# A change to a kernel

A Trainium2 kernel in Tile. Each change is traced through the code before it is run; then its result is given, and at the end why.

## The inputs

From the reference program:

~~~python
D_MODEL = 1024
BATCH = 1
SEQ = 1024
DEPTH = 1
CHUNK = 64
Q_BLOCK = 128
SB_HEADS = 8
SB_HEAD_DIM = 64
SB_WIDTH = SB_HEADS * SB_HEAD_DIM
HG_HEADS = 4
HG_HEAD_DIM = 128
HG_WIDTH = HG_HEADS * HG_HEAD_DIM
N_BRANCH = 2
D_FF = 4 * D_MODEL
IN_COLS = 3 * SB_WIDTH + 4 * HG_WIDTH + N_BRANCH * D_MODEL
EPS = 1e-6
kernel_name = "hybrid_stickbreak_hgrn2_gated_merge"
_drawn_inputs = setup_inputs
def setup_inputs(seed: int = 0) -> dict:
    key = jax.random.key(seed)
    ks = jax.random.split(key, 14)
    f32 = jnp.float32
    def nrm(k, shape, fan_in):
        return jax.random.normal(k, shape, f32) * (fan_in ** -0.5)
    return {
        "x": jax.random.normal(ks[0], (BATCH, SEQ, D_MODEL), f32),
        "norm1_g": 1.0 + 0.05 * jax.random.normal(ks[1], (DEPTH, D_MODEL), f32),
        "w_in": nrm(ks[2], (DEPTH, D_MODEL, IN_COLS), D_MODEL),
        "b_gate": 0.05 * jax.random.normal(ks[3], (DEPTH, N_BRANCH * D_MODEL), f32),
        "lb_logits": 0.5 * jax.random.normal(ks[4], (DEPTH + 1, HG_WIDTH), f32),
        "hg_norm_g": 1.0 + 0.05 * jax.random.normal(ks[5], (DEPTH, HG_WIDTH), f32),
        "w_o_sb": nrm(ks[6], (DEPTH, SB_WIDTH, D_MODEL), SB_WIDTH),
        "w_o_hg": nrm(ks[7], (DEPTH, HG_WIDTH, D_MODEL), HG_WIDTH),
        "w_out": nrm(ks[8], (DEPTH, D_MODEL, D_MODEL), D_MODEL),
        "norm2_g": 1.0 + 0.05 * jax.random.normal(ks[9], (DEPTH, D_MODEL), f32),
        "w_ff1": nrm(ks[10], (DEPTH, D_MODEL, D_FF), D_MODEL),
        "w_ff2": nrm(ks[11], (DEPTH, D_FF, D_MODEL), D_FF),
        "final_g": 1.0 + 0.05 * jax.random.normal(ks[12], (D_MODEL,), f32),
    }
def setup_inputs(seed=0):
    import zlib
    import numpy as np
    out = dict(_drawn_inputs(seed))
    spreads = {}
    factors = {'b_gate': 6.422, 'lb_logits': 2.921, 'hg_norm_g': 3.533}
    for name, (base, spread) in spreads.items():
        noise = np.random.default_rng([zlib.crc32(name.encode()), seed]).standard_normal(out[name].shape)
        drawn = base * np.exp(spread * noise) if base else spread * noise
        out[name] = __import__('jax').numpy.asarray(drawn.astype(out[name].dtype))
    for name, factor in factors.items():
        out[name] = (out[name] * factor).astype(out[name].dtype)
    return out
~~~

## The kernel

This version passes the check below. Parts that the changes do not touch are left out, as marked.

~~~python
# ... lines 1 to 5 stand in the diff
from concourse._compat import with_exitstack
from concourse.masks import make_identity, make_upper_triangular
F32 = mybir.dt.float32
F32R = mybir.dt.float32r
I32 = mybir.dt.int32
U8 = mybir.dt.uint8
AF = mybir.ActivationFunctionType
# ... lines 13 to 16 left out
P = 128
T = 1024
D = 1024
NT = T // P
KT = D // P
SBW = 512
HGW = 512
NHS = 8
DHS = 64
# ... lines 26 to 30 left out
C_F, C_I, C_QH, C_GH = 1536, 2048, 2560, 3072
C_GA, C_GB = 3584, 4608
# ... lines 33 to 50 left out
):
    nc = tc.nc
    X = x[0]
    OUT = out[0]
    W_IN, W_OSB, W_OHG, W_OUT = w_in[0], w_o_sb[0], w_o_hg[0], w_out[0]
# ... lines 56 to 60 left out
    spool = ctx.enter_context(tc.tile_pool(name="slots", bufs=N_FULL))
    hpool = ctx.enter_context(tc.tile_pool(name="halves", bufs=N_HALF))
    wpool = ctx.enter_context(tc.tile_pool(name="wts", bufs=2))
    psum = ctx.enter_context(tc.tile_pool(name="psum", bufs=8, space=PSUM))
    def slot(name, dt=F32):
        return spool.tile([P, 1024], dt, tag="s", name=name)
# ... lines 67 to 70 left out
    def bank(name):
        return psum.tile([P, 512], F32, tag="p", name=name)
    scratch = ctx.enter_context(
        tc.tile_pool(name="scratch", bufs=1, space=bass.MemoryType.DRAM)
    )
    def dram(name, shape):
        return scratch.tile(shape, F32, tag=name, name=name)
# ... lines 78 to 84 left out
    def after(ins, earlier):
        if earlier is not None and earlier.ins is not ins.ins:
            tc.add_manual_dep(ins.ins, earlier.ins.name, NOSYNC, reason="issue order")
        return ins
    def open_block(name):
        cur[0] = name
        lane = lanes[name]
        lane.gates = (lane.last,)
        if name == "main":
            lane.ends.append(lane.last)
        else:
            ends = lanes["main"].ends
            lane.gates += tuple(ends[-AHEAD : len(ends) - AHEAD + 1])
# ... lines 98 to 108 left out
    def load(dst, src):
        last_load[0] = after(nc.sync.dma_start(dst, src), last_load[0])
# ... lines 111 to 128 left out
    def hi_lo(h, l, src):
        hi_copy(h, src)
        return lo_sub(l, src, h)
    def mul(out, a, b):
        return nc.vector.tensor_tensor(out=out, in0=a, in1=b, op=ALU.mult)
# ... lines 134 to 141 left out
    def halves():
        return ((i, slice(i * 512, (i + 1) * 512)) for i in range(2))
# ... lines 144 to 147 left out
        for _ in range(n):
# ... lines 149 to 167 left out
    def load_vectors(i, j):
        prow[i] = slot_n(f"prow{i}", P)[:, 0:P]
        r0 = 0
        for src, n in vectors[i:j]:
            load(prow[i][r0 : r0 + n, :], src.rearrange("(a b) -> a b", b=P))
            r0 += n
    def turn_vectors(i, j):
        c0, n = (sum(n for _, n in v) for v in (vectors[:i], vectors[i:j]))
# ... lines 176 to 236 left out
    class Acts:
# ... lines 238 to 246 left out
        def mov(self, kt, half):
# ... lines 248 to 254 left out
    def norm_transpose(acts, half, b0, n, between=None):
# ... lines 256 to 264 left out
        ahead = 6 if between else 0
# ... lines 266 to 289 left out
    class Quads:
# ... lines 291 to 295 left out
        def fill(self, q, b0, src, name):
# ... lines 297 to 316 left out
        def split(self, i, kp, src, pr=0, n=4):
            if (i, kp) not in self.hl:
                self.hl[i, kp] = tuple(slot(f"sq{n_}{i}{kp}", F32R) for n_ in "hl")
            h, l = (self.part(t, pr, n) for t in self.hl[i, kp])
            self.last_lo = hi_lo(h, l, self.part(src, pr, n))
        def sums(self, pr, n, first=True, then=True):
# ... lines 323 to 354 left out
        def form(self, i, k, c0=0, n=512):
# ... lines 356 to 358 left out
    class Unit:
        late = False
        roomy = ()
# ... lines 362 to 369 left out
        def load(self, upto=None):
            self.raw = self.raw or []
            for i, dmas in list(enumerate(self.pieces))[len(self.raw) : upto]:
                if i in self.roomy:
                    r = slot(f"{self.name}r{i}")
                else:
                    r = wpool.tile([P, 1024], F32, tag="raw", name=f"{self.name}r{i}")
                for lo_c, n, src in dmas:
                    kt = src.shape[1]
                    dst = r.rearrange("p (k c) -> p k c", k=kt)
                    load(dst[:, :, lo_c : lo_c + n], src)
                self.raw.append(r)
        def split(self, upto=None):
# ... lines 383 to 389 left out
                    h = wpool.tile([P, 1024], F32R, tag="whi", name=f"{self.name}h{i}")
                    l = wpool.tile([P, 1024], F32R, tag="wlo", name=f"{self.name}l{i}")
# ... lines 392 to 403 left out
        for mat, c0, n in parts:
# ... lines 405 to 415 left out
        def add(self, units, body):
            self.jobs.append((units, body))
            return len(self.jobs)
# ... lines 419 to 456 left out
        def advance(self, n, upto):
            for _ in range(n):
                if self.pos >= upto or not self.step():
                    return
        def finish(self, upto):
            while self.pos < upto:
                if not self.step():
                    return
    st = Stream()
    def three(ps, wh, wl, xh, xl, first, last, goes_on=False):
        matmul(ps, wh, xh, start=first, stop=False, skip_group_check=goes_on)
        matmul(ps, wh, xl, start=False, stop=False, skip_group_check=goes_on)
        matmul(ps, wl, xh, start=False, stop=last, skip_group_check=goes_on)
    def proj_half(ps, hl, mov, nk, half, wcol=lambda k: k * P, ts=slice(0, 512)):
        wh, wl = hl
        for kt in range(nk):
            c = wcol(kt)
            xh, xl = (t[:, ts] for t in mov(kt, half))
            three(ps, wh[:, c : c + P], wl[:, c : c + P], xh, xl, kt == 0, kt == nk - 1)
            if kt % 2 == 1:
                yield
# ... lines 478 to 484 left out
        return st.add([u for _, u, _ in group], body)
    def token_steps(name, unit, acts, tbs, epilogue, n):
        pk = 1024 // n
        for tb in tbs:
            ps = bank(f"{name}_{tb}")[:, 0:n]
            for kt in range(KT):
                sh, sl = acts.stat(kt, tb)
                wh, wl = unit.hl[kt // pk]
# ... lines 493 to 525 left out
    def first_norms(tbs):
        (l, lc), (r, rc) = halves()
        means = half_means(tbs)
        for tb in tbs:
            first = tb == tbs[0]
# ... lines 531 to 552 left out
    vt, qk, osb = {}, {}, {}
# ... lines 554 to 567 left out
    def v_moves():
# ... lines 569 to 578 left out
        while v_stored:
# ... lines 580 to 583 left out
            end = vd[(tb + 1) * P : (tb + 1) * P + 1].rearrange("o (h d) -> d (o h)", d=DHS)
# ... lines 585 to 605 left out
    class FirstUnit(Unit):
        def load(self, upto=None):
            if self.raw is None:
                r = wpool.tile([P, 1024], F32, tag="raw", name=f"{self.name}r0")
                dst = r.rearrange("p (k c) -> p k c", k=KT)
                for ks in (slice(0, 4), slice(4, 8)):
                    for c, n, src in self.pieces[0]:
                        load(dst[:, ks, c : c + n], src[:, ks])
                self.raw = [r]
                self.hl = [
                    tuple(
                        wpool.tile([P, 1024], F32R, tag=n, name=f"{self.name}{n}")
                        for n in ("whi", "wlo")
                    )
                ]
        def split(self, part=None):
            if part is None:
                return
            cs = slice(part * 512, (part + 1) * 512)
            (h, l), r = self.hl[0], self.raw[0]
            hi_lo(h[:, cs], l[:, cs], r[:, cs])
    def first_job():
# ... lines 628 to 630 left out
        u_v.roomy = range(4)
        open_banks = {}
        def v_part(tb, kt, hi=True, lo=True):
# ... lines 634 to 636 left out
            sh, sl = xn.stat(kt, tb)
            wh, wl = (w[:, kt % 2 * 512 : (kt % 2 + 1) * 512] for w in u_v.hl[kt // 2])
# ... lines 639 to 653 left out
        def body():
# ... lines 655 to 678 left out
    turn_lo, scored = [None], [None]
# ... lines 680 to 685 left out
        for s0 in range(0, nk, step):
# ... lines 687 to 723 left out
    def turn(h, qb, between):
# ... lines 725 to 738 left out
        tiles = wTt[h, qc]
# ... lines 740 to 743 left out
        order = list(enumerate(tiles))
        for i, (th, tl) in order[::-1] if qb == NT - 1 else order:
# ... lines 746 to 752 left out
            for kb in range(n):
                s0 = (4 * i + kb) * P
# ... lines 755 to 762 left out
    to_come, od = {}, {}
    def values(h, qc):
        open_block("main")
        tiles = wTt.pop((h, qc))
# ... lines 767 to 780 left out
        for b in range(2):
            qb = 2 * qc + b
            kept = nc.scalar.activation(
                osb[h][:, qb * P : (qb + 1) * P], po[:, b * P : (b + 1) * P], AF.Identity,
                bias=v_end[:, qb, h : h + 1],
# ... lines 786 to 792 left out
    def keep_attended(queue=nc.scalar, behind=None):
# ... lines 794 to 800 left out
    hg_sum, hg_level = [None], [None]
# ... lines 802 to 805 left out
    def f_epilogue(h):
        def ep(ps, half):
# ... lines 808 to 810 left out
            nc.scalar.activation(as_half(pp, half), ps, AF.Sigmoid)
            nc.vector.tensor_scalar(
                out=k, in0=k, scalar1=oml[:, h : h + 1], scalar2=None, op0=ALU.mult
            )
            nc.vector.tensor_scalar(
# ... lines 816 to 819 left out
                op0=ALU.mult,
# ... lines 821 to 823 left out
    class ByParts(Unit):
        def split(self, upto=None):
            self.load()
            if self.hl is None:
                self.hl = []
            if upto is not None:
                Unit.split(self, upto)
    val_t, stored = {}, []
    u_i = wide_unit("wi", W_IN, C_I, HGW)
    u_i.__class__ = ByParts
    def turn_values(behind):
        while stored:
            t, vd = stored.pop()
# ... lines 837 to 839 left out
    def i_job():
        unit = u_i
        def ep(ps, tb):
            pair = tb // 2
            if tb % 2 == 0:
                val_t[pair] = slot(f"v{pair}")
            cs = slice(tb % 2 * 512, (tb % 2 + 1) * 512)
            turn_values(nc.scalar.copy(val_t[pair][:, cs], ps))
            if tb >= NT // 2 and tb % 2:
                vd = dram(f"vd{tb}", [P, 1024])
                nc.scalar.dma_start(vd, val_t[pair])
                stored.append((val_t[pair], vd))
        return st.add([unit], lambda: token_steps("pji", unit, xn, (*range(4, NT), *range(4)), ep, n=HGW))
    def silu_epilogue(h, key):
        def ep(ps, half):
# ... lines 855 to 861 stand in the diff
                return
            mul(t, ps, t)
        return ep
    j_f, j_q = {}, {}
    def f_job(h):
        u = cols_unit(f"wf{h}", [(W_IN, C_F + h * P, P)])
        j_f[h] = proj_jobs([(f"pjf{h}", u, f_epilogue(h))], xn)
    def q_job(h):
        u = cols_unit(f"wq{h}", [(W_IN, C_QH + h * P, P)])
        j_q[h] = proj_jobs([(f"pjq{h}", u, silu_epilogue(h, "q"))], xn)
# ... lines 872 to 874 left out
    def make_masks():
# ... lines 876 to 880 left out
        after(nc.vector.tensor_tensor(out=m_gt, in0=m_x, in1=m_s, op=ALU.is_gt), bounded[0])
        nc.vector.tensor_tensor(out=m_x, in0=m_x, in1=m_s, op=ALU.bitwise_xor)
        def add_mask(l, m_if, *ops):
# ... lines 884 to 886 left out
            for op in ops or (ALU.mult,):
# ... lines 888 to 891 left out
                masks.append(m)
        add_mask(0, m_gt)
        for l in range(1, 5):
            add_mask(l, m_gt, ALU.mult, ALU.is_gt)
# ... lines 896 to 899 left out
    def hg_levels(h):
        dec, k, q = (hg[h, n] for n in ("pp", "k", "q"))
        sc = hg[h, "sc"] = slot(f"sc{h}")
        def crossed(t, side, H, c=None, last=False):
            n = (512 if c is None else P) // (2 * H)
            step = 512 if H > 16 else 512 - H if side else 512 + H
# ... lines 906 to 957 left out
        def lay_half(l, S, half):
            H = 1 << l
            side = 1 if l > 4 else 1 - half
# ... lines 961 to 974 left out
        def diagonal(sums, behind=None):
# ... lines 976 to 978 left out
        for _, cs in halves():
# ... lines 980 to 985 left out
        for l in range(7):
            H = 1 << l
            n = T // (2 * H)
            if l < 2:
                sums = sums_of(pairs)
# ... lines 991 to 1024 left out
    def hg_tail(h):
# ... lines 1026 to 1034 left out
        for half in range(2):
# ... lines 1036 to 1044 left out
        for half in range(2):
# ... lines 1046 to 1050 left out
            for j in range(4 - half):
# ... lines 1052 to 1056 left out
                else:
                    hg_sum[0] = nc.vector.scalar_tensor_tensor(
# ... lines 1059 to 1062 left out
                        op0=ALU.mult,
                        op1=ALU.add,
                    )
        yield
        ons = []
        for half in range(2):
            open_block("main")
            po = bank(f"pho{h}_{half}")
            ssq = small.tile([P, 4], F32, tag="ssq4", name=f"hss{h}_{half}")
            on = slot_n(f"hon{h}_{half}", 512)
            for j in range(4):
                c = 4 * half + j
                cs, js = slice(c * P, (c + 1) * P), slice(j * P, (j + 1) * P)
# ... lines 1076 to 1078 left out
            for j in range(4):
                js = slice(j * P, (j + 1) * P)
                nc.scalar.activation(on[:, js], po[:, js], AF.Square, accum_out=ssq[:, j : j + 1])
            rstd = inv_rms(ssq, 4, 1.0 / P, f"hn{h}_{half}")
            mul(chunks(on), chunks(po), rstd.unsqueeze(2).to_broadcast([P, 4, P]))
            ons.append(on)
            yield
        for half, cs in halves():
            open_block("main")
            pot = bank(f"pot{h}_{half}")
            for j in range(4):
                js = slice(j * P, (j + 1) * P)
                transpose(pot[:, js], ons[half][:, js])
            nc.scalar.activation(
                as_half(on_t[:, cs], half), of_half(pot, half), AF.Copy,
                scale=prm[:, HGN + h : HGN + h + 1],
            )
            yield
        ohg[h] = on_t
    class Split:
        def __init__(self, name):
            self.name = name
            self.t = {}
        def put(self, i, src, behind=None):
            h, l = slot(f"{self.name}h{i}", F32R), slot(f"{self.name}l{i}", F32R)
            after(hi_lo(h, l, src), behind)
            self.t[i] = (h, l)
        def mov(self, kt, half):
# ... lines 1107 to 1113 stand in the diff
    def add(out, a, b):
        return nc.vector.tensor_tensor(out=out, in0=a, in1=b, op=ALU.add)
    def sub(out, a, b):
        return nc.vector.tensor_tensor(out=out, in0=a, in1=b, op=ALU.subtract)
    NG = KT + 2
    pd = [dram(f"pd{cb}", [P, 2, 512]) for cb in range(NG)]
    gd = [dram(f"gd{cb}", [P, 512]) for cb in range(NG)]
    yd = [dram(f"yd{cb}", [P, 2, 512]) for cb in range(KT)]
    tws = dram("tw", [512, 4, 512])
    tw = {i: tws[:, i - 1, :] for i in range(1, 5)}
    fd = {m: [dram(f"fd{m}{kp}", [P, 2, 512]) for kp in range(2)] for m in ("1", "2", "3", "4", "a")}
    def out_block(i, j):
        return W_OUT[i * 512 : (i + 1) * 512, j * 512 : (j + 1) * 512]
    def out_weight_sums():
        b11, b12, b21, b22 = (out_block(i, j) for i in range(2) for j in range(2))
        plain = ((1, b11), (3, b12), (2, b22), (4, b21))
        summed = ((1, b12), (3, b22), (2, tw[1]), (4, tw[2]))
        for op, ways in ((ALU.bypass, plain), (ALU.add, summed)):
            for i, src in ways:
                for r in range(4):
                    rs = slice(r * P, (r + 1) * P)
                    after(nc.gpsimd.dma_start(tw[i][rs], src[rs], accum_op=op), scored[0])
                    yield
    def gate_bias(which, cb):
        return prm[:, BG + which * KT + cb : BG + which * KT + cb + 1]
    def gate_cols(which, cb):
        if cb < KT:
            c0 = (C_GA, C_GB)[which] + cb * P
        else:
            c0 = C_GH + (2 * (cb - KT) + which) * P
        return slice(c0, c0 + P)
    class RawUnit(Unit):
        late = True
        turned = 0
        def __init__(self, cb):
# ... lines 1149 to 1153 left out
            if cb < KT:
                self.roomy = (1,)
        def split(self):
            if self.hl is not None:
                return
            self.load()
            ra, rb = self.raw
            h, l = (
                wpool.tile([P, 1024], F32R, tag=t, name=f"{self.name}{t}") for t in ("whi", "wlo")
            )
            hi_lo(h, l, ra)
            self.hl = [(h, l)]
        def split_t(self, behind=None, upto=3):
            ra, rb = self.raw
            while self.turned < upto:
                self.turned += 1
                if self.turned == 1:
                    after(sub(rb, ra, rb), behind)
                elif self.turned == 2:
                    after(sub(rb[:, 512:], rb[:, 512:], rb[:, 0:512]), behind)
                else:
                    t = slot(f"{self.name}t", F32R)
                    self.hl.append((t[:, 0:512], t[:, 512:]))
                    after(hi_lo(*self.hl[1], rb[:, 512:]), behind)
    raw_units = [RawUnit(cb) for cb in range(NG)]
    def raw_job(cb):
        u = raw_units[cb]
        def steps_of(ps, wt, w0, half_, k0, start):
            wh, wl = u.hl[wt]
            for k in range(4):
                c = (w0 + k) * P
                xh, xl = xn.mov(k0 + k, half_)
                three(
# ... lines 1187 to 1203 stand in the diff
            u.split_t()
# ... lines 1205 to 1211 stand in the diff
            yield from steps_of(ps, 0, 4, 0, 4, False)
            if cb < KT:
                nc.scalar.activation(g1, ps, AF.Sigmoid, bias=gate_bias(0, cb))
            else:
# ... lines 1216 to 1326 stand in the diff
                    self.raw[i][:, s_ * 512 : (s_ + 1) * 512].rearrange("p (k c) -> p k c", k=4),
                    W_IN[i * 512 : (i + 1) * 512, gate_cols(which, cb)].rearrange(
                        "(k p) c -> p k c", p=P
                    ),
                )
            if cb >= KT:
                return
            self.wo = half(f"wor{cb}")
            load(
                self.wo.rearrange("p (k c) -> p k c", k=4),
                W_OHG[:, cb * P : (cb + 1) * P].rearrange("(k p) c -> p k c", p=P),
            )
        def load_sums(self):
# ... lines 1340 to 1342 left out
            if cb >= KT:
                load_g1(cb)
                return
            self.y = slot(f"yr{cb}")
            load(self.y.rearrange("p (k t) -> p k t", k=2), yd[cb])
        def split(self, behind=None):
            cb = self.cb
# ... lines 1350 to 1357 stand in the diff
                else wpool.tile([P, 1024], F32R, tag=t, name=f"{t}g{cb}")
                for t in ("whi", "wlo")
            )
            after(hi_lo(h, l, r1), behind)
            self.w = {6: (h[:, s0], l[:, s0]), 3: (h[:, s1], l[:, s1])}
            sub(r0[:, s1], r1[:, s1], r0[:, s1])
            h, l = (slot(f"tg{n}{cb}", F32R) for n in "hl")
            after(hi_lo(h, l, r0), behind)
            self.w.update({5: (h[:, s0], l[:, s0]), 7: (h[:, s1], l[:, s1])})
            if cb >= KT:
                return
            h, l = (half(f"wo{n}{cb}", F32R) for n in "hl")
            hi_lo(h, l, self.wo)
            self.hg = h, l
        def product(self, i, ps, start):
            open_block("fill")
            wh, wl = self.w[i]
            for k in range(4):
                c = k % 2 * 512
                xh, xl = (t[:, c : c + 512] for t in forms[i, k // 2])
                ws = slice(k * P, (k + 1) * P)
                three(ps, wh[:, ws], wl[:, ws], xh, xl, start and k == 0, k == 3, True)
        def hg_product(self, i):
            open_block("fill")
            ps = bank(f"pyh{self.cb}_{i}")
# ... lines 1383 to 1395 stand in the diff
                if which == 1:
                    muls(u2_sum)
                a_hg.put(h, ohg[h], u2_sum)
            def muls(behind=None):
                for (_, cs), t in zip(halves(), (first, second)):
                    after(mul(ohg[h][:, cs], ohg[h][:, cs], t), behind)
            if which == 0:
                muls()
            owed_gated.append(rest)
        def x6(self):
            self.X = bank(f"gX{self.cb}")
            self.product(6, self.X, True)
            self.u2 = half(f"gu{self.cb}")
            self.u2_sum = add(self.u2, self.p[:, 0:512], self.X)
            while owed_lo:
                after(owed_lo.pop()(), self.u2_sum)
            while owed_gated:
                owed_gated.pop(0)(self.u2_sum)
        def y5(self):
            self.Y = bank(f"gY{self.cb}")
            self.product(5, self.Y, True)
        def x7(self):
            self.product(7, self.X, False)
# ... lines 1419 to 1426 stand in the diff
                self.gated(0, g1r[self.cb], self.p[:, 512:1024])
                return
            ps = self.hg_product(1)
            p1, p14, y = self.p[:, 0:512], self.p[:, 512:1024], self.y[:, 512:1024]
            mul(y, y, p14)
            mul(p1, p1, ps)
            add(y, y, p1)
            self.out(1, y)
        def y3(self):
            self.product(3, self.Y, False)
            add(self.u2, self.u2, self.Y)
            self.gate(self.u2, 1)
        def early_half(self):
            if self.cb >= KT:
                self.gated(1, self.u2, self.p[:, 0:512])
# ... lines 1442 to 1444 left out
            mul(self.u2, self.u2, ps)
            add(y, y, self.u2)
            self.out(0, y)
        def out(self, i, y):
            kp, j = self.cb // 2, self.cb % 2
            if i == 0:
# ... lines 1451 to 1454 left out
                owed_lo.append(lambda: self.late_form(lo_sub(l, y, h), y))
            if self.cb < 4:
                return
            def put(m, t):
                nc.gpsimd.dma_start(fd[m][kp - 2][:, j, :], t)
            a, b = gp[self.cb - 4].y, self.y
            a11, a21, a12, a22 = (t[:, c : c + 512] for t in (a, b) for c in (0, 512))
            if i == 1:
                s1 = half(f"fs1{self.cb}")
                sub(s1, a21, a22)
                put("a", a22)
                sub(a21, a11, a21)
                sub(a11, s1, a11)
                if self.cb == KT - 1:
                    last_form.update({"3": a21, "2": a11})
                else:
                    put("3", a21)
                    put("2", a11)
                put("1", s1)
# ... lines 1474 to 1481 left out
    gates_in = gp[KT:] + [gp[4 * i + j] for j in range(4) for i in range(2)]
    SB_HELD = {KT: 4}
    def next_pair(n, m, behind):
        n.split(behind)
# ... lines 1486 to 1488 left out
    def gates():
        for v, n, m in zip(gates_in, gates_in[1:] + [None], gates_in[2:] + [None] * 2):
            v.x6()
            v.y5()
            if n and v.cb:
                next_pair(n, m, v.u2_sum if v.cb < KT else None)
            elif not n:
# ... lines 1496 to 1507 stand in the diff
    hres = []
    hn = Quads()
    hsrc, hd = {}, {}
    g2b = [None]
    def norm2_token(tb):
        hsrc[tb] = slot(f"hn{tb}")
        parts = 2 if tb == NT - 1 else 1
        cuts = [slice(i * D // parts, (i + 1) * D // parts) for i in range(parts)]
        sums = []
        for i, cs in enumerate(cuts):
# ... lines 1518 to 1524 left out
            sums.append(ssq)
        r = inv_rms(sums, 1, 1.0 / D, f"n2_{tb}")
        yield
        for cs in cuts:
            turn_dve(
                nc.vector.scalar_tensor_tensor(
                    out=hsrc[tb][:, cs], in0=hres[tb][:, cs], scalar=r, in1=g2b[0][:, cs],
                    op0=ALU.mult, op1=ALU.mult,
                )
            )
        hd[tb] = dram(f"hd{tb}", [P, D])
        after(nc.gpsimd.dma_start(hd[tb], hres[tb]), last_power[0])
    def out_unit(name, src):
        pieces = [src[i * 256 : (i + 1) * 256, :].rearrange("(k p) c -> p k c", p=P) for i in range(2)]
        return Unit(f"wout{name}", [[(0, 512, t)] for t in pieces], wide=True)
    out_form = {"11": out_unit("11", out_block(0, 0))}
    merged = {}
    def out_operands(w=(), m=(), behind=False):
        for n in w:
            out_form[n] = out_unit(n, tw[int(n)] if len(n) == 1 else out_block(int(n[0]) - 1, int(n[1]) - 1))
            out_form[n].split()
        for n in m:
# ... lines 1547 to 1561 left out
            def split(raw=raw):
                for h, l, r in raw:
                    hi_lo(h, l, r)
# ... lines 1565 to 1567 left out
    def out_product(ps, a, w, tb, start):
        open_block("fill")
        for k in range(4):
            c = k % 2 * 512
            sh, sl = (t[:, c + tb * P : c + (tb + 1) * P] for t in merged[a][k // 2])
            wh, wl = (t[:, c : c + 512] for t in out_form[w].hl[k // 2])
# ... lines 1574 to 1654 left out
    class UpPair:
        def __init__(self, j):
            self.j = j
        def load(self):
            self.raw = []
            for i in range(2):
                if self.j < 3:
                    r = slot(f"w1_{self.j}r{i}")
                else:
                    r = wpool.tile([P, 1024], F32, tag="raw", name=f"w1_{self.j}r{i}")
                r = r.rearrange("p (k c) -> p k c", k=4)
                src = W_F1[i * 512 : (i + 1) * 512, self.j * 256 : (self.j + 1) * 256]
                load(r, src.rearrange("(k p) c -> p k c", p=P))
                self.raw.append(r)
        def split(self):
            self.split_b11()
            self.split_b2()
        def split_b11(self):
            j = self.j
            r0 = self.raw[0]
# ... lines 1675 to 1683 left out
        def split_b2(self):
            j, r1 = self.j, self.raw[1]
            d_h, d_l = (
                (
                    slot(f"{t}u{j}", F32R)
                    if j == 2
                    else wpool.tile([P, 1024], F32R, tag=t, name=f"{t}u{j}")
# ... lines 1691 to 1697 left out
        def sums(self):
            r0, r1 = self.raw
            b11, b12, b21, b22 = (r[:, :, c : c + P] for r in (r0, r1) for c in (0, P))
            first = sub(b11, b12, b11)
# ... lines 1702 to 1719 left out
        def product(self, i, ps, start, stop=False, c0=0, n=512, ks=range(4)):
            open_block("fill")
            wh, wl = self.w[i]
            for k in ks:
                xh, xl = hn.form(i, k, c0, n)
                three(
                    ps[:, c0 : c0 + n], wh[:, k], wl[:, k], xh, xl, start and k == 0, k == 3, True
                )
        def put(self, m, t, n=1):
            dst = ad[self.j // 2][:, m - 1 : m - 1 + n, self.j % 2, :]
            nc.sync.dma_start(dst, t.rearrange("p (m t) -> p m t", m=n))
        def w1(self, c0=0, n=512):
# ... lines 1732 to 1737 left out
        def w2(self, c0=0, n=512, ks=range(4)):
# ... lines 1739 to 1841 left out
    def half_ssq(tb, n, behind=None):
# ... lines 1843 to 1852 left out
        else:
            ins = nc.gpsimd.tensor_scalar(
# ... lines 1855 to 1858 left out
        cs = slice(c0, c0 + 256)
# ... lines 1860 to 1870 left out
        for n, cs in (
            (n, slice(h.start + p * 512 // parts, h.start + (p + 1) * 512 // parts))
            for p in range(parts)
            for n, h in halves()
            if n in sides
        ):
# ... lines 1877 to 1899 left out
        s_, raw = {}, {}
        for m, b0, b1, _ in GROUPS[gi]:
# ... lines 1902 to 1905 left out
                    t = wpool.tile([P, 1024], F32, tag="raw", name=f"w2_{i}{q}")
# ... lines 1907 to 1918 left out
    def down_split(i):
# ... lines 1920 to 1922 left out
        s_, raw = din.pop(i)
        ops[i] = []
        for n_, (m, b0, b1, sign) in enumerate(GROUPS[gi]):
            tag = f"{m}_{c}"
            src = raw[b0]
            if b1 is not None:
                src = raw["12" if m == 3 else b1]
                ins = (add if sign > 0 else sub)(src, raw[b0], raw[b1])
# ... lines 1931 to 1941 left out
            sh, sl = (two_rows(slot(f"s{n}{tag}", F32R)) for n in "hl")
            after(hi_lo(sh, sl, s_[m]), behind)
            ops[i].append((m, sh, sl, th, tl))
    def down_products(c, tb, m, sh, sl, th, tl, c0=0, n=512, first=0, last=NCH - 1):
# ... lines 1946 to 1948 left out
        ts_, cs = slice(tb * P, (tb + 1) * P), slice(c0, c0 + n)
# ... lines 1950 to 1954 left out
    def land(m, tb, part=slice(0, 512)):
        for q, sign in LANDS[m]:
            h = hres[2 * tb + int(q[0]) - 1]
            c0 = (int(q[1]) - 1) * 512
            cs = slice(c0 + part.start, c0 + part.stop)
            ins = (add if sign > 0 else sub)(h[:, cs], h[:, cs], pmb[m, tb][:, part])
        return ins
    def mlp_down():
        for i, (gi, c) in enumerate(steps):
# ... lines 1964 to 1974 left out
            else:
                for tb in range(3):
# ... lines 1977 to 1979 left out
                    if tb == 2:
                        y = slot(f"y{NT - 3}")
                        roots[NT - 3] = None, y
                        product = times_gain(NT - 3, 512, None)
# ... lines 1984 to 2013 left out
            if last and c < 4:
# ... lines 2015 to 2018 left out
                mul(hres[2 * c + 1][:, 0:512], hres[2 * c + 1][:, 0:512], gfb[0][:, 0:512])
# ... lines 2020 to 2033 left out
    open_block("main")
    keep_warm(1)
    norm_transpose(xn, 0, 0, 2, lambda: keep_warm(1))
    st.advance(4, 1)
    u_v.split(2)
    norm1((2, 3), half_means((2, 3)))
    lo_now()
    st.advance(3, 1)
    norm_transpose(xn, 0, 2, 2)
    u_v.split()
    st.advance(5, 1)
    norm1(range(4, NT))
    st.advance(8, 1)
    norm_transpose(xn, 1, 0, 4)
    st.advance(4, 1)
    turns["on"] = False
    turn_vectors(1, 6)
    lower_bounds()
    make_masks()
    st.advance(8, j_qk[0])
    scores(*items[0])
# ... lines 2055 to 2064 stand in the diff
            weights(*items[i + 1])
        if i + 2 < len(items):
            st.finish(j_qk[items[min(i + 4, len(items) - 1)][0]])
# ... lines 2068 to 2074 stand in the diff
        done = want
        before = ready.popleft() if ready else None
        def between():
            if before:
                values(*before)
        r = turn(*it, between)
        if i == len(items) - 2:
            attended[0] = turn_lo[0]
        if it[1] != NT - 1:
            between()
# ... lines 2085 to 2100 stand in the diff
            for g in (lev, tail):
                if g is tail and h == 1 and turned and going and st.pos < j_i:
                    continue
                turned = turned or g is tail
                if next(g, StopIteration) is not StopIteration:
                    going = True
                    owed += FILL[h]
                    st.advance(int(owed), upto)
# ... lines 2109 to 2115 stand in the diff
    first = pairs[:2]
    turns["on"], turns["act"], turns["dve"] = True, None, None
    out_start()
    g2b[0] = slot("g2b")
    load(g2b[0], norm2_g[0].partition_broadcast(P))
    sides = {}
    def norm_from(tb):
        sides[tb] = norm2_token(tb)
        next(sides[tb])
    def norm_to(tb):
        for _ in sides[tb]:
            pass
    for tb in range(NT):
# ... lines 2129 to 2132 left out
        if tb in (4, 6):
            turns["on"] = tb == 4
            hn.fill(0, tb - 4, hsrc, "hn")
# ... lines 2136 to 2138 left out
    first[0].w1(0, 256)
    hn.fill(1, 0, hsrc, "hn")
    first[0].w1(256, 256)
    norm_to(NT - 1)
    first[1].w1()
    hn.sums(0, 2, then=False)
    hn.fill(1, 2, hsrc, "hn")
    pairs[2].split_b11()
    first[0].w2()
    first[1].w2()
    for u in first:
        last_evac[0] = after(u.sum_hi(1), last_evac[0])
    hn.sums(2, 2, then=False)
    first[0].sum_lo(1)
    hn.sum_form(6)
    after(first[1].sum_lo(1), hn.last_lo)
    pairs[2].w1()
    for u in first:
        u.x6()
    first[0].sum_split(0)
# ... lines 2159 to 2166 left out
    hn.sums(0, 4, first=False)
# ... lines 2168 to 2178 left out
def kernel(**inputs):
# ... lines 2180 to 2186 left out
    for name in _INS:
        a = _np.ascontiguousarray(inputs[name])
        arrays[f"in_{name}_dram"] = a
        args.append(
            nc.dram_tensor(
# ... lines 2192 to 2194 left out
    for i, (shape, dtype) in enumerate(_OUTS):
        dt = _mybir.dt.from_np(_np.dtype(dtype))
        args.append(nc.dram_tensor(f"out_{i}_dram", shape, dt, kind="ExternalOutput").ap())
# ... lines 2198 to 2202 left out
~~~

## The check

Each version is built for the chip and then run in the instruction-level simulator with its race detector on. The run must end, and the outputs must be finite and agree with the reference within bounds. A version can fail by a data race, a semaphore race, a deadlock, NaN or inf, wrong values, a read of memory that it has not written, or a refusal by the build. The simulator fills memory that was never written with NaN and refuses most reads of bytes that still belong to an earlier tile. Tile gives a tile its slot at its first write; tiles of one tag take their slots in the order in which the code first writes them, while other ready work may be reordered; a deadlock over slots is found when the kernel is built.

## Change 1, to the kernel above

~~~diff
--- before.py
+++ after.py
@@ -1,5 +1,6 @@
 from collections import deque
 from contextlib import ExitStack
+from itertools import chain
 import concourse.bass as bass
 import concourse.tile as tile
 from concourse import mybir
@@ -855,7 +856,7 @@
             t = hg_slot(h, key, half)
             ps, t = of_half(ps, half), as_half(t, half)
             nc.scalar.activation(t, ps, AF.Sigmoid)
-            if h < 2:
+            if h < 1:
                 x = as_half(slot_n(f"qx{h}_{half}", 512), half)
                 nc.scalar.copy(x, ps)
                 owed_wlo.append(lambda: mul(t, x, t))
@@ -1107,7 +1108,7 @@
             h, l = self.t[kt]
             s = slice(half * 512, (half + 1) * 512)
             return h[:, s], l[:, s]
-    a_sb, a_hg = Split("asb"), Split("ahg")
+    a_hg = Split("ahg")
     mgs = Acts("ms")
     def half(name, dt=F32):
         return hpool.tile([P, 512], dt, tag="h", name=name)
@@ -1187,17 +1188,18 @@
                     ps, wh[:, c : c + P], wl[:, c : c + P], xh, xl, start and k == 0, k == 3, True
                 )
                 if k % 2 == 1:
+                    if cb == KT - 1:
+                        next(side[0], None)
                     yield
         def body():
             p1, p14, g1 = (half(f"{n}_{cb}") for n in ("p1", "p14", "g1"))
             ps, p4 = bank(f"pga{cb}"), bank(f"pgq{cb}")
-            if 6 <= cb < KT:
-                load_g1(cb - 6)
-            if 5 <= cb < KT:
-                sb_units[cb - 5].load()
             if 3 <= cb < KT - 1:
                 osb[cb - 3] = slot(f"osr{cb}")
                 load(osb[cb - 3], od[cb - 3])
+            if cb == KT - 1:
+                sb_load(SB_ORDER[0])
+                side.extend((sb_forms(), sum_forms()))
             yield from steps_of(ps, 0, 0, 0, 0, True)
             hi_behind[0] = nc.scalar.copy(p1, ps)
             nc.scalar.dma_start(pd[cb][:, 0, :], p1)
@@ -1205,7 +1207,7 @@
             st.prefetch()
             hi_behind[0] = None
             yield from steps_of(p4, 1, 0, 1, 4, True)
-            add(p14, p1, p4)
+            sub(p14, p4, p1)
             if cb == 3 or cb == KT - 1:
                 whole_input(1, int(cb == KT - 1))
             nc.gpsimd.dma_start(pd[cb][:, 1, :], p14)
@@ -1216,111 +1218,211 @@
                 nc.scalar.activation(g1, ps, AF.Sigmoid)
                 mul(g1, ps, g1)
             nc.scalar.dma_start(gd[cb], g1)
-            if 4 <= cb < KT:
-                a_sb.put(cb - 4, osb.pop(cb - 4))
         return st.add([u], body)
     side, g1r = [], {}
     def load_g1(cb):
         g1r[cb] = half(f"g1r{cb}")
         load(g1r[cb], gd[cb])
     forms, whole = {}, {}
-    WAIT = 7
     def whole_input(i, j):
         for kp in range(2):
             h, l = (t.bitcast(F32) for t in xn.t[i, 2 * j + kp])
             nc.gpsimd.dma_start(l, h, accum_op=ALU.add)
             whole[i, j, kp] = l
     def sum_forms():
-        raw = whole
-        def split(m, kp, src):
-            forms[m, kp] = tuple(slot(f"gs{n}{m}{kp}", F32R) for n in "hl")
-            hi_lo(*forms[m, kp], src)
+        def split(m, i, j):
+            for kp in range(2):
+                forms[m, kp] = tuple(slot(f"gs{n}{m}{kp}", F32R) for n in "hl")
+                hi_lo(*forms[m, kp], whole[i, j, kp])
+                yield
+        def add_up(i, j, i2, j2):
+            for kp in range(2):
+                nc.gpsimd.dma_start(whole[i, j, kp], whole[i2, j2, kp], accum_op=ALU.add)
+                yield
+        yield from add_up(1, 1, 1, 0)
         for j in range(2):
             whole_input(0, j)
-        yield from range(WAIT)
-        s1, s2 = {}, {}
-        for kp in range(2):
-            s1[kp] = slot(f"gs1{kp}")
-            ins = add(s1[kp], raw[1, 0, kp], raw[1, 1, kp])
-            if kp == 0:
-                after(ins, hg_sum[0])
             yield
-        for kp in range(2):
-            split(5, kp, s1[kp])
-            yield
-        for kp in range(2):
-            s2[kp] = slot(f"gs2{kp}")
-            sub(s2[kp], s1[kp], raw[0, 0, kp])
-            yield
-            split(6, kp, s2[kp])
-            yield
+        yield
+        yield from add_up(1, 0, 0, 0)
+        yield from split(5, 1, 1)
+        yield from add_up(0, 0, 1, 1)
+        yield
+        yield from split(7, 1, 0)
         gates_in[0].load()
         gates_in[0].load_sums()
-        for kp in range(2):
-            s3 = slot(f"gs3{kp}")
-            sub(s3, raw[0, 0, kp], raw[1, 0, kp])
-            split(7, kp, s3)
+        yield
+        yield from add_up(0, 1, 0, 0)
+        yield from split(6, 0, 0)
+        gates_in[0].split()
+        yield
+        yield
+        yield from split(3, 0, 1)
+    SB_ORDER = (1, 6, 5, 7, 3, 4, 2)
+    sb_raw, sb_w, sb_s, sb_bank, sb_sum = {}, {}, {}, {}, {}
+    tv13 = dram("tv13", [512, 512])
+    tv = {1: tv13[0:256], 3: tv13[256:512]}
+    tv.update({i: dram(f"tv{i}", [256, 512]) for i in (2, 4)})
+    def sb_block(i, j):
+        return W_OSB[i * 256 : (i + 1) * 256, j * 512 : (j + 1) * 512]
+    def sb_weight_sums():
+        for t, op, src in (
+            (1, ALU.bypass, sb_block(0, 0)),
+            (3, ALU.bypass, sb_block(0, 1)),
+            (1, ALU.add, sb_block(0, 1)),
+            (3, ALU.add, sb_block(1, 1)),
+            (2, ALU.bypass, tv[1]),
+            (2, ALU.add, sb_block(1, 1)),
+            (4, ALU.bypass, tv[2]),
+            (4, ALU.add, sb_block(1, 0)),
+        ):
+            after(nc.gpsimd.dma_start(tv[t], src, accum_op=op), scored[0])
             yield
-        gates_in[0].split()
-        for kp in range(2):
-            s4 = slot(f"gs4{kp}")
-            sub(s4, raw[0, 1, kp], s2[kp])
-            split(3, kp, s4)
-            yield
-        gates_in[1].load()
-    sb_units = []
-    def sb_job(cp):
-        src = W_OSB[:, cp * 256 : (cp + 1) * 256].rearrange("(k p) c -> p k c", p=P)
-        unit = Unit(f"wo0{cp}", [[(0, 256, src)]])
-        unit.roomy = (0,)
-        sb_units.append(unit)
+    def sb_load(m):
+        plain = {1: (0, 0), 2: (1, 0), 3: (1, 1)}
+        sums = {5: 1, 7: 3, 6: 2, 4: 4}
+        src = sb_block(*plain[m]) if m in plain else tv[sums[m]]
+        sb_raw[m] = wpool.tile([P, 1024], F32, tag="raw", name=f"wo{m}r")
+        load(
+            sb_raw[m].rearrange("p (k c) -> p k c", k=2),
+            src.rearrange("(k p) c -> p k c", p=P),
+        )
+    def sb_split(m):
+        sb_w[m] = tuple(
+            wpool.tile([P, 1024], F32R, tag=t, name=f"wo{m}{t}") for t in ("whi", "wlo")
+        )
+        hi_lo(*sb_w[m], sb_raw.pop(m))
+    def sb_form(m):
+        h, l = sb_s[m] = tuple(slot(f"as{n}{m}", F32R) for n in "hl")
+        if m in (2, 4):
+            c0 = 0 if m == 2 else 512
+            r = slot(f"asr{m}")
+            for kk in range(2):
+                load(r[:, kk * 512 : (kk + 1) * 512], od[2 + kk][:, c0 : c0 + 512])
+            hi_lo(h, l, r)
+            return
+        first, c0 = {1: (0, 0), 6: (0, 0), 5: (2, 512), 7: (0, 512), 3: (2, 0)}[m]
+        for kk in range(2):
+            cs = slice(kk * 512, (kk + 1) * 512)
+            hi_lo(h[:, cs], l[:, cs], osb[first + kk][:, c0 : c0 + 512])
+    def sb_forms():
+        l, r = (cs for _, cs in halves())
+        pairs_ = ((osb[0], osb[2]), (osb[1], osb[3]))
+        sb_load(SB_ORDER[1])
+        sb_form(1)
+        yield
+        for a, b in pairs_:
+            sub(b[:, r], a[:, r], b[:, r])
+        yield
+        for a, _ in pairs_:
+            sub(a[:, r], a[:, l], a[:, r])
+        yield
+        for a, b in pairs_:
+            sub(a[:, l], b[:, r], a[:, l])
+        yield
+        for a, b in pairs_:
+            add(b[:, l], b[:, l], a[:, l])
+        yield
+        sb_split(1)
+        yield
+    def sb_job(order):
+        def product(m, cp):
+            open_block("fill")
+            (wh, wl), (sh, sl) = sb_w[m], sb_s[m]
+            name = {3: "Y", 5: "Y", 2: "W"}.get(m, "X")
+            start = m in (1, 5, 2)
+            if start:
+                sb_bank[name, cp] = bank(f"pys{name}{cp}")
+            ps = sb_bank[name, cp]
+            for k in range(2):
+                c = k * 512 + cp * P
+                ks = slice(k * 512, (k + 1) * 512)
+                three(
+                    ps, wh[:, c : c + P], wl[:, c : c + P], sh[:, ks], sl[:, ks],
+                    start and k == 0, k == 1, True,
+                )
+            return ps
+        def kept(ps, name):
+            t = half(name)
+            nc.scalar.copy(t, ps)
+            return t
+        def stored(cb, i, t, queue):
+            queue.dma_start(yd[cb][:, i, :], t)
+        def gated(cb, t):
+            g = g1r.pop(cb)
+            mul(t, t, g)
+            stored(cb, 0, t, nc.gpsimd)
+        def end(m, cp, ps):
+            if m == 1:
+                sb_sum[cp] = slot(f"pu{cp}")
+                nc.scalar.copy(sb_sum[cp][:, 0:512], ps)
+            p1, u2 = (sb_sum[cp][:, cs] for _, cs in halves())
+            if m == 6:
+                nc.scalar.copy(u2, ps)
+            elif m == 7:
+                t = kept(ps, f"yt{cp}")
+                sub(t, sb_bank["Y", cp], t)
+                stored(cp + 4, 1, t, nc.gpsimd)
+                load_g1(cp + 4)
+            elif m == 3:
+                sub(u2, ps, u2)
+                gated(cp + 4, u2)
+            elif m == 4:
+                stored(cp, 1, kept(ps, f"yz{cp}"), nc.scalar)
+                load_g1(cp)
+            elif m == 2:
+                add(p1, p1, ps)
+                gated(cp, p1)
         def body():
-            if cp == 0:
-                side.append(sum_forms())
-            for j in range(2):
-                cb = 2 * cp + j
-                if 1 < cb + 1 < KT:
-                    load_g1(cb + 1)
-                g1 = g1r[cb]
-                for i, cs in halves():
-                    ps = bank(f"pys{cb}_{i}")
-                    for _ in proj_half(
-                        ps, unit.hl[0], a_sb.mov, 4, i, lambda k: k * 256 + j * P
-                    ):
-                        next(side[0], None)
-                        yield
-                    if i == 0:
-                        mul(g1, ps, g1)
-                        nc.gpsimd.dma_start(yd[cb][:, i, :], g1)
-                    else:
-                        y = half(f"ys{cb}")
-                        nc.scalar.copy(y, ps)
-                        nc.scalar.dma_start(yd[cb][:, i, :], y)
-        return st.add([unit], body)
+            if order[0] == SB_ORDER[0]:
+                for _ in side[0]:
+                    pass
+                side.pop(0)
+            for m in order:
+                n = SB_ORDER.index(m)
+                ahead = SB_ORDER[n + 1 : n + 3]
+                for cp in range(4):
+                    end(m, cp, product(m, cp))
+                    if cp == 0 and ahead:
+                        sb_split(ahead[0])
+                        if len(ahead) > 1:
+                            sb_load(ahead[1])
+                    if cp == 1 and ahead:
+                        sb_form(ahead[0])
+                    if m == 4 and cp == 3:
+                        gates_in[1].load()
+                    next(side[0], None)
+                    yield
+        made = Unit("sb", [])
+        made.late, made.hl = True, []
+        return st.add([made], body)
     for h in range(1, NHS):
         j_qk[h] = proj_jobs([qk_item(h)], xn)
-        if h == 2:
+        if h == 3:
             raw_job(KT)
-        if h == 4:
-            q_job(0)
+    q_job(0)
     f_job(0)
     f_job(1)
+    j_att = j_f[1]
     q_job(1)
+    j_i = i_job()
     f_job(2)
-    j_att = raw_job(KT + 1)
     q_job(2)
-    j_i = i_job()
+    raw_job(KT + 1)
     f_job(3)
     q_job(3)
     j_raw = [raw_job(cb) for cb in range(KT)]
-    j_sb = [sb_job(cp) for cp in range(4)]
+    j_sb = [sb_job(SB_ORDER[:-1]), sb_job(SB_ORDER[-1:])]
     class GatePair:
         def __init__(self, cb):
             self.cb = cb
         def load(self):
             cb = self.cb
             self.raw = [
-                wpool.tile([P, 1024], F32, tag="raw", name=f"wg{cb}r{i}") for i in range(2)
+                slot(f"wg{cb}r{i}")
+                if self is gates_in[0]
+                else wpool.tile([P, 1024], F32, tag="raw", name=f"wg{cb}r{i}")
+                for i in range(2)
             ]
             for i, s_, which in ((0, 0, 0), (0, 1, 1), (1, 1, 1)):
                 load(
@@ -1350,8 +1452,11 @@
             r0, r1 = self.raw
             s0, s1 = slice(0, 512), slice(512, 1024)
             first = behind if self is gates_in[3] else None
-            after(sub(r0[:, s0], r0[:, s1], r0[:, s0]), first)
-            sub(r1[:, s0], r1[:, s1], r0[:, s0])
+            after(sub(r0[:, s0], r0[:, s0], r0[:, s1]), first)
+            nc.vector.scalar_tensor_tensor(
+                out=r1[:, s0], in0=r0[:, s0], scalar=-1.0, in1=r1[:, s1],
+                op0=ALU.mult, op1=ALU.subtract,
+            )
             h, l = (
                 slot(f"{t}g{cb}", F32R)
                 if self is gates_in[0]
@@ -1383,13 +1488,17 @@
             for _ in proj_half(ps, self.hg, a_hg.mov, 4, i):
                 pass
             return ps
-        def gate(self, t, which):
+        def gate(self, t, which, sign=1.0):
             if self.cb < KT:
-                nc.scalar.activation(t, t, AF.Sigmoid, bias=gate_bias(which, self.cb))
+                nc.scalar.activation(
+                    t, t, AF.Sigmoid, bias=gate_bias(which, self.cb), scale=sign
+                )
             else:
                 s = half(f"gs{self.cb}")
-                nc.scalar.activation(s, t, AF.Sigmoid)
-                mul(t, t, s)
+                nc.scalar.activation(s, t, AF.Sigmoid, scale=sign)
+                nc.vector.scalar_tensor_tensor(
+                    out=t, in0=t, scalar=sign, in1=s, op0=ALU.mult, op1=ALU.mult
+                )
         def gated(self, which, first, second):
             h = 2 * (self.cb - KT) + which
             def rest(u2_sum):
@@ -1419,8 +1528,8 @@
             p1, p14 = self.p[:, 0:512], self.p[:, 512:1024]
             self.y_sum = add(p1, p1, self.Y)
             add(p1, p1, self.X)
-            add(p14, p14, self.X)
-            self.gate(p1, 1)
+            sub(p14, p14, self.X)
+            self.gate(p1, 1, -1.0)
             self.gate(p14, 0)
         def late_half(self):
             if self.cb >= KT:
@@ -1496,12 +1605,12 @@
                 out_form["11"].split(1)
                 last_lo[0] = v.u2_sum
                 out_form["11"].split()
-            st.advance(SB_HELD.get(v.cb, 0), j_sb[3])
+            st.advance(SB_HELD.get(v.cb, 0), j_sb[1])
             v.x7()
             if not v.cb:
                 next_pair(n, m, v.y_sum)
             v.late_half()
-            st.finish(j_sb[3])
+            st.finish(j_sb[1])
             v.y3()
             v.early_half()
         owed_lo.pop()()
@@ -2055,10 +2164,10 @@
     weights(*items[0])
     st.advance(4, j_qk[0])
     scores(*items[1])
-    n_fill = 9 * (NHS - 1 + 5) + 10
+    n_fill = 9 * (NHS - 1 + 3) + 3
     n_first = 4
     ready = deque()
-    wsums = out_weight_sums()
+    wsums = chain(out_weight_sums(), sb_weight_sums())
     done = 0
     for i, it in enumerate(items):
         if i + 1 < len(items):
@@ -2068,7 +2177,7 @@
             scores(*items[i + 2])
         if i < 2:
             v_moves()
-        if i % 2 == 1:
+        if i % 2 == 1 or i % 8 == 0:
             next(wsums, None)
         want = n_first + (i + 1) * (n_fill - n_first) // len(items)
         st.advance(want - done, j_att)
@@ -2085,16 +2194,16 @@
         if r:
             ready.append(r)
     st.finish(j_att)
-    st.advance(1, j_q[2])
+    st.advance(1, j_q[1])
     while ready:
         values(*ready.popleft())
     keep_attended(nc.sync)
-    FILL = (3.4, 2.0, 2.6, 2.6, 2.9)
+    FILL = (3.6, 2.5, 2.8, 2.8, 3.0)
     owed = 0.0
     for h in range(NHG + 1):
         lev = hg_levels(h) if h < NHG else iter(())
         tail = hg_tail(h - 1) if h > 0 else iter(())
-        upto = (j_i, j_raw[1], j_raw[6], j_sb[1], j_sb[2])[h]
+        upto = (j_i, j_raw[0], j_raw[5], j_sb[0], j_sb[0])[h]
         going, turned = True, False
         while going:
             going = False
@@ -2109,7 +2218,7 @@
                     owed -= int(owed)
         if h + 1 < NHG:
             st.finish(max(j_f[h + 1], j_q[h + 1]))
-    st.finish(j_sb[2])
+    st.finish(j_sb[0])
     for _ in side[0]:
         pass
     gates()
~~~

### Trace

1. The diff, hunk by hunk.
- `chain` imported.
- `silu_epilogue`: the deferred path (`qx`, `owed_wlo`) now serves `h < 1` only.
- `a_sb` removed.
- `raw_job`: at `cb == 7` it calls `sb_load(1)`, starts `sb_forms` and `sum_forms`, and steps `side[0]`; `p14 = p4 - p1`.
- `sum_forms`: sums by accumulating gpsimd DMAs, in place in the `whole` tiles (tag "s").
- New DRAM `tv13`, `tv2`, `tv4`; `sb_load` (tag "raw"), `sb_split` ("whi", "wlo"), `sb_form` (tag "s"), `sb_job` (banks X, Y, W per `cp`, tag "p", 8 slots).
- Job order changed; `gates_in[0]` raw goes to slots.
- `GatePair.split`, `gate`, `x7`: signs.
- `j_sb` indices, `n_fill`, `wsums`, `FILL`, `upto`.

2. Gate forms. A11, A12, A21, A22 stand for `whole[0,0]`, `[0,1]`, `[1,0]`, `[1,1]`. In written order: (1,1) = A22+A21 = F5; (1,0) = A21+A11 = F7; (0,0) = A11+A21+A22 = F6, since `add_up(1, 0, 0, 0)` reads A11 before `add_up(0, 0, 1, 1)` overwrites it; (0,1) = A12+F6 = F3. All are tracked tiles, so each accumulate waits for the earlier DMA on those bytes. The Trainium skill, "DMA: Bandwidth & Descriptors", allows accumulate only from GpSimd, and these use `nc.gpsimd`. `whole[1,1]` is written by `whole_input(1, 1)` inside raw job 7; `sum_forms` runs only after `side.pop(0)` in the first `sb_job`, later.

3. Gate weights. `r0 = [B11|B12]`, `r1[s1] = B22`. W5 = B11−B12; `-1*r0[s0] - r1[s1]` gives W6 = B12−B11−B22; W3 = B22; W7 = B22−B12. The raw job's `split_t` gives p4 = A22·(B12−B22−B11+B21).

4. Do the signs expand correctly? u2 = P1 + F6·W6 = A11(B12−B22) + (A21+A22)W6. `y3`: Y = F5·W5 + F3·B22; u2+Y = A11B12 − A11B22 − (A21+A22)B22 + (A12+A11+A21+A22)B22 = A11B12 + A12B22 = C12, gate 1. `x7`: X = F6·W6 + F7·W7 = −A11B11 − A21B11 + A22W6. p1+Y+X = −A21B12 − A22B22 = −C22, and `self.gate(p1, 1, -1.0)` restores it; scale applies before bias. p14−X = p4 − A11B11 − X = A21B11 + A22B21 = C21, gate 0. All three agree. In the silu branch `t*sign*s` gives silu(C22). `scale=1.0` with a pointer bias is an ordinary ACTIVATE.

5. `tv`: tv1 = B11+B12, tv3 = B12+B22, tv2 = B11+B12+B22, tv4 = tv2+B21, with [256,512] blocks on both sides. `tv13` halves are disjoint rows. How many `next` calls? `out_weight_sums` yields 2·4·4 = 32, the new one 8: 40 needed. The old rule `i % 2 == 1` supplied 32, which fits 64 items (8 heads × 8 blocks; the `items` line is left out). Adding `i % 8 == 0` gives 8 more: 40, the last at i = 63. `sb_load(4)` reads tv4 far later. The count closes exactly.

6. `sb_forms`, with a = heads 0,1 (A11 left, A21 right) and b = heads 2,3 (A12, A22). `osb[0..3]` are loaded in raw jobs 3..6. `sb_form(1)` splits A11 before any overwrite. Then b.r = A21−A22 (m5), a.r = A11−A21 (m7), a.l = A21−A22−A11 (m6), b.l = A12+A21−A22−A11 (m3). m2, m4 reload A12, A22 from `od[2+kk]`. Raw job 7 yields six times; the generator needs six `next` calls, and the first `sb_job` drains any rest.

7. Products per `cp` (weights: m6 tv2, m5 tv1, m7 tv3, m4 tv4, m3 B22, m2 B21).
- After m6, X = A11B11 + (A21−A22−A11)(B11+B12+B22), copied to u2.
- m7: X += (A11−A21)(B12+B22), so X = A21B11 − A22·tv2. `sub(t, Y, t)` with Y = (A21−A22)(B11+B12) gives A21B12 + A22B22 = C22, stored at `cp+4`, half 1.
- m3: Y += m3·B22; Y − u2 = A21B12 − (A21−A22−A11)B12 − A22B12 + A12B22 = A11B12 + A12B22 = C12, gated by `g1r[cp+4]`.
- m4: X += A22·tv4 = A21B11 + A22B21 = C21. m2: p1 + A12B21 = C11.
All four land in the right `yd` entries. `load_g1` precedes each `g1r.pop`; `gd[cb]` comes from the raw jobs. Each bank is opened once with `start`, one group per bank; `sub(t, sb_bank["Y"], t)` has one PSUM input.

8. PSUM slots. X0..3 live m1→m4, Y0..3 live m5→m3: 8 of 8 from m5, cp=3, to m3, cp=0. Does another bank get written first in that window? `hg_tail` takes `pho`, `pot` interleaved with these steps. A `pho` first written in the window would wait for Y0, whose last product is written later in the code. Tile may run that later ready work first unless a NoSync gate holds it: "fill" gates on `ends[-AHEAD : len(ends)-AHEAD+1]`, main work some blocks back. AHEAD and the yield counts of `hg_levels` are left out. Order by estimate: `j_sb[0]` holds 24 steps, the window is steps 12 to 17; `upto` for h = 2 stops at `j_raw[5]`, leaving 2×6 raw steps plus 24 for h = 3 and 4. `pho` needs two banks one after another, `pot` two. With `FILL[4] = 3.0`, the window overlaps either `hg_levels(3)`/`hg_tail(2)` or `hg_tail(3)`. Whether a main-lane bank falls inside those six steps cannot be fixed from the printed lines. If it does, the main write waits for Y0's release at m3, which is 1 to 5 fill steps later; a cycle through the "fill" gate needs AHEAD further main blocks to open in between, about two at 2.8–3 steps per yield. The question stays open.

9. W banks: m2 runs inside `gates`, `SB_HELD = {8: 4}` advancing four steps after `x6`, `y5` of cb 8: gX, gY plus four W, each released by its `add`. Six at most.

10. Weight tags, 2 slots each. "raw": loads 1, 6 during raw job 7; `wo6r` waits on the release of raw 7's `ra`, whose readers (`split`, `split_t`) need neither. `wo6r` written before `sb_split(1)`: both slots taken by wo1, wo6 once `ra`, `rb` go; fine. Thereafter at m, cp=0: split n+1 frees a slot, load n+2 takes it. `gates_in[0]` moved to slots, out of this ring. `gates_in[1].load()` comes at m4, cp=3, after `sb_split(2)` at m4, cp=0 freed the last. "whi": m and m+1 live. In `gates`, `next_pair` splits `gates_in[1]` into whi while wo2 holds one slot and wo4 is released: two, enough.

11. Does `gates_in[0].load_sums` run in time? `sum_forms` has about 24 yields, the first job 24 steps, and `for _ in side[0]` drains it before `gates()`. `g1r[8]` comes from `raw_job(KT)`, early. The "s" and "h" totals (N_FULL, N_HALF) are left out and cannot be formed.

12. Reordered jobs: `j_att = j_f[1]`; `n_fill` = 93 against 7·9 + 3·9 + 7 raw steps, and `advance` stops at `upto`, `finish` completes it. `st.finish(max(j_f, j_q))` precedes each `hg_levels` after the first.

13. Weighing. Algebra, DMA ordering and counts close. No fault is certain. The riskiest place is the full PSUM ring of step 8, where a slot deadlock is possible; it is eased by `sub(u2, ps, u2)` at m3 releasing each Y within a few steps. Slot-pool exhaustion ranks next. The forecast is a pass.

Verdict before the run: it passes the check (chance of passing: 62 in 100).

### Result

The version passed the check. It also gave the right result on a Trainium2 chip.

## Why change 1 passed

A near version deadlocked:

~~~text
DeadlockException: Deadlock detected!
Tile wo2r_5484 (needed by I-5485, InstDMACopy from kernel.py::111) is waiting for a slot of tag 'raw' of pool 'wts' (bufs=2); all of that tag's slots are held by wg8r0_5449, wg8r1_5450.
If the tiles on a line above must be live at the same time, raise bufs= for their tag or give some of them another tag.
  line 2303, in kernel: with _tile.TileContext(nc) as tc:
~~~

From that version to this one:

~~~diff
--- before.py
+++ after.py
@@ -1256,5 +1256,4 @@
         yield from split(6, 0, 0)
         gates_in[0].split()
-        gates_in[1].load()
         yield
         yield
@@ -1391,4 +1390,6 @@
                     if cp == 1 and ahead:
                         sb_form(ahead[0])
+                    if m == 4 and cp == 3:
+                        gates_in[1].load()
                     next(side[0], None)
                     yield
@@ -1419,5 +1420,8 @@
             cb = self.cb
             self.raw = [
-                wpool.tile([P, 1024], F32, tag="raw", name=f"wg{cb}r{i}") for i in range(2)
+                slot(f"wg{cb}r{i}")
+                if self is gates_in[0]
+                else wpool.tile([P, 1024], F32, tag="raw", name=f"wg{cb}r{i}")
+                for i in range(2)
             ]
             for i, s_, which in ((0, 0, 0), (0, 1, 1), (1, 1, 1)):
~~~

The tightest place is tag "raw" of `wts`, which has two slots (`bufs=2`). The change streams seven weight tiles through it: each `sb_load` takes a slot (two before `sb_job` starts, five as `sb_load(ahead[1])`), and `sb_split` frees one. The rule comes from the check and the message: tiles of one tag are first written in code order, and a slot cycle is found at build.

In the near version `GatePair.load` took both raw tiles of `gates_in[0]` from that tag. `wg8r0` and `wg8r1` held both slots when `wo2r`, the last `sb_load`, asked for one. The message names the holders but not the whole cycle. The code gives the rest. `hi_lo(h, l, r1)` and `hi_lo(h, l, r0)` in `GatePair.split` (step 20) must run before the two tiles are released, and they first write tiles of tag "s". Those come in code order after `asr4` of `sb_form(4)` (step 18), whose `load` is chained by `last_load` behind the load of `wo2r` (step 17). The build gave no program.

Two edits separate this version from the near one, and the first removes the holders that the message names. First, `slot(f"wg{cb}r{i}")` `if self is gates_in[0]` moves those tiles to tag "s". Second, `gates_in[1].load()` leaves `sum_forms` for `if m == 4 and cp == 3`. That is step 24, after `sb_load(2)` (m = 3, cp = 0) and `sb_split(2)` (m = 4, cp = 0), so both raw slots are free or about to be. Left in `sum_forms`, after its 19th yield (step 20), the load would come while `wo2r` was still unsplit, and its readers run only in `gates`. That version was not run alone, so the second edit is not shown to be needed.

The trace in hindsight. Step 10 decided it: it named both lines that separate the two versions. One detail in it is false: `rb` of raw job 7 holds no "raw" slot, since `self.roomy = (1,)` takes it from tag "s".

Step 8's count holds: the ring is full from step 12 to step 17, and `sub(u2, ps, u2)` frees Y0 at step 17 and Y3 at step 20, as step 13 says. Step 6 mislabels its tiles: each of `osb[0..3]` there meets 128 rows of `W_OSB`, two heads of 64, so a is heads 0 to 3 and b is heads 4 to 7; its algebra stands.

Step 11's "about 24 yields" recounts to 23.

Steps 5, 8, 11 and 12 rested on left-out lines (`items`, `AHEAD`, `N_FULL`, `N_HALF`). The build settles the PSUM-ring and pool-exhaustion doubts: neither deadlocks.

To carry over. When a change streams new tiles through a two-slot tag, list every first write to that tag in code order, including prefetches made by interleaved generators. For each one, check that a slot's releasing reader does not sit behind that write.
